# A change to a kernel

A Trainium2 kernel in Tile. Each change is traced through the code before it is run; then its result is given, and at the end why.

## The inputs

From the reference program:

~~~python
D_MODEL = 1024
BATCH = 1
SEQ = 256
DEPTH = 2
CONV_CH = D_MODEL // 2
CONV_WIDTH = 31
SB_HEADS = 8
SB_HEAD_DIM = 64
SB_WIDTH = SB_HEADS * SB_HEAD_DIM
Q_BLOCK = 128
EV_IN = 2 * CONV_CH + 3 * SB_WIDTH
EV_OUT_IN = CONV_CH + SB_WIDTH
LRU_WIDTH = D_MODEL
LRU_BLOCKS = 8
LRU_BLOCK_SIZE = LRU_WIDTH // LRU_BLOCKS
LRU_CONV_WIDTH = 4
LRU_C = 8.0
N_GROUPS = 4
EXPERTS_PER_GROUP = 4
N_EXPERTS = N_GROUPS * EXPERTS_PER_GROUP
TOP_K = 2
GROUP_SCORE_K = 2
D_FF_EXPERT = 512
MOE_BLOCK = 128
N_EVEN = (DEPTH + 1) // 2
N_ODD = DEPTH // 2
EPS = 1e-6
GRID_W = 64
CTX_LEN = 256
HEAD_DIM = 64
BLOCK = 128
WINDOW = 128
A_HEADS = 4
A_KV_HEADS = 2
B_HEADS = 4
B_KV_HEADS = 2
C_HEADS = 8
C_Q_RANK = 256
C_KV_RANK = 128
C_NOPE_DIM = 64
C_ROPE_DIM = 32
C_V_DIM = 64
D_MIX = (A_HEADS + B_HEADS) * HEAD_DIM + C_HEADS * C_V_DIM
D_FF = 4 * D_MODEL
ROPE_THETA = 10000.0
NORM_EPS = 1e-6
NEG_INF = -1e30
DEEPNORM_ALPHA = (2 * DEPTH) ** 0.25
DEEPNORM_BETA = (8 * DEPTH) ** -0.25
def setup_inputs(seed=0):
    out = dict(first_inputs(seed))
    for name, value in second_inputs(seed + 1).items():
        if name != "x":
            out[name + "_2"] = value
    return out
def setup_inputs(seed=0):
    import zlib
    import numpy as np
    out = dict(_drawn_inputs(seed))
    spreads = {}
    factors = {'ev_dw_b': 3.266,
     'ev_ln_g': 3.429,
     'ev_ln_b': 5.492,
     'ev_q_g': 2.865,
     'ev_k_g': 4.342,
     'od_conv_b': 2.675,
     'od_rg_b': 8.0,
     'od_ig_b': 4.665,
     'ctx_2': 6.501,
     'c_ctx_2': 2.748,
     'b_mod_2': 7.107,
     'sink_a_2': 64.0,
     'q_norm_b_2': 8.0,
     'k_norm_b_2': 8.0,
     'mla_q_norm_2': 8.0,
     'mla_kv_norm_2': 8.0,
     'w_uq_2': 5.377,
     'w_uk_2': 5.838}
    for name, (base, spread) in spreads.items():
        noise = np.random.default_rng([zlib.crc32(name.encode()), seed]).standard_normal(out[name].shape)
        drawn = base * np.exp(spread * noise) if base else spread * noise
        out[name] = __import__('jax').numpy.asarray(drawn.astype(out[name].dtype))
    for name, factor in factors.items():
        out[name] = (out[name] * factor).astype(out[name].dtype)
    return out
~~~

## The kernel

This version passes the check below. Parts that the changes do not touch are left out, as marked.

~~~python
import math
from contextlib import ExitStack, contextmanager
import numpy as np
import concourse.bacc as bacc
import concourse.bass as bass
import concourse.tile as tile
from concourse import mybir
from concourse.bass_utils import run_bass_kernel_spmd
F32 = mybir.dt.float32
F32R = mybir.dt.float32r
BF16 = mybir.dt.bfloat16
I32 = mybir.dt.int32
AF = mybir.ActivationFunctionType
OP = mybir.AluOpType
AX = mybir.AxisListType
PSUM = bass.MemoryType.PSUM
# ... lines 17 to 23 stand in the diff
BIG = 1e30
def _t8(v):
    v = np.asarray(v)
    return np.ascontiguousarray(v.reshape(-1, 128).T)
def _strips(w):
    w = np.asarray(w)
    k, n = w.shape
    return w.reshape(k // 128, 128, n // 128, 128).transpose(2, 1, 0, 3)
def _consts():
    c = {}
    i = np.arange(128)
    c["ident"] = np.eye(128)
# ... lines 36 to 51 left out
    def tab(rd):
# ... lines 53 to 57 left out
        a = np.concatenate([row[:, None] * inv, col[:, None] * inv], axis=-1).astype(np.float32)
# ... lines 59 to 75 left out
    c["iota"] = np.tile(i[None, :], (128, 1)).astype(np.float32)
    c["lower"] = np.tile((i[None, :4] < i[:4, None]).reshape(1, 16), (128, 8))
    b1 = ("tri_incl", "tri_strict", "sb_mask", "selr", "iota", "lower")
    b2 = ("wm01", "wm10", "rot64", "rot32", "cos64", "sin64", "cos32", "sin32")
# ... lines 80 to 83 left out
def _params(a):
# ... lines 85 to 87 left out
    def rows(v):
        return np.tile(np.asarray(v).reshape(1, -1), (128, 1))
# ... lines 90 to 126 left out
def prep(a):
    a = {k: np.asarray(v) for k, v in a.items()}
    r = {}
    r["xT"] = a["x"][0].T.reshape(8, 128, S).transpose(1, 0, 2)
    r["cT"] = a["ctx_2"][0].T.reshape(8, 128, S).transpose(1, 0, 2)
    for i, g in enumerate(_consts()):
        r[f"cst{i}"] = np.concatenate([v for _, v in g], 1)
    r["pv"] = np.concatenate([v for _, v in _params(a)], 1)
    r["mod_w"] = a["mod_w"]
    r["w_mod2"] = a["w_mod_2"]
    ev = a["ev_in_w"][0]
    r["ev_in"] = _strips(ev[:, :2048])
    r["ev_v"] = ev[:, 2048:].reshape(4, 2, 128, 512).transpose(0, 2, 1, 3)
    r["ev_out"] = _strips(a["ev_out_w"][0]).reshape(8, 128, 2, 4, 128).transpose(2, 0, 1, 3, 4)
    r["od_in"] = _strips(a["od_in_w"][0])
    r["od_gate"] = np.stack([a["od_rg_w"][0], a["od_ig_w"][0]]).transpose(2, 0, 1, 3)
    r["od_out"] = _strips(a["od_out_w"][0])
    r["w1"], r["w3"], r["w2"] = a["ex_w1"], a["ex_w3"], a["ex_w2"]
    hp = [0, 2, 1, 3]
    def heads(w, n, order):
        return np.concatenate([w[..., h * n:(h + 1) * n] for h in order], -1)
    wi, vi, kr, uq, wo = [], [], [], [], []
    for l in range(2):
        w = a["w_in_2"][l]
        o = np.cumsum([0, 256, 128, 128, 256, 128, 128, 256, 128, 32])
        aq, ak, av, bq, bk, bv, cq, ckv, ckr = [w[:, o[i]:o[i + 1]] for i in range(9)]
        wi.append(_strips(np.concatenate([heads(aq, 64, hp), ak, heads(bq, 64, hp), bk, cq, ckv], 1)))
        vi.append(np.concatenate([av, bv], 1).reshape(2, 4, 128, 256).transpose(0, 2, 1, 3))
        kr.append(np.tile(ckr.reshape(8, 128, 1, 32), (1, 1, 4, 1)).transpose(1, 0, 2, 3).reshape(128, 1024))
        u = a["w_uq_2"][l].reshape(256, 8, 96)
        un = u[:, :, :64].reshape(256, 512)
        ur = u[:, :, 64:].reshape(256, 256)
        uq.append(_strips(np.concatenate([un, ur], 1)))
        q = a["w_out_2"][l]
        q = np.concatenate([q[64 * h:64 * h + 64] for h in (0, 2, 1, 3, 4, 6, 5, 7)] + [q[512:]], 0)
        wo.append(_strips(q))
    r["wi2"], r["vi2"], r["kr2"] = np.stack(wi), np.stack(vi), np.stack(kr)
    r["uq2"], r["wo2"] = np.stack(uq).transpose(0, 2, 1, 3, 4), np.stack(wo)
    r["ukv2"] = np.concatenate([a["w_uk_2"], a["w_uv_2"]], 2)
    r["fc1"] = np.stack([_strips(a["w_fc1_2"][l]) for l in range(2)])
    r["fc2"] = np.stack([np.stack([_strips(a["w_fc2_2"][l][1024 * q:1024 * q + 1024]) for q in range(4)])
                         for l in range(2)])
    return {k: np.ascontiguousarray(v) for k, v in r.items()}
def body(tc, A, out, co, po):
    nc = tc.nc
    V, G, T, SC, SY = nc.vector, nc.gpsimd, nc.tensor, nc.scalar, nc.sync
    RW = "tile"
    RAW, HL = 6, 3
    with ExitStack() as ctx:
        keep = ctx.enter_context(tc.tile_pool(name="keep", bufs=1))
        wp = ctx.enter_context(tc.tile_pool(name="wp", bufs=1))
        sm = ctx.enter_context(tc.tile_pool(name="sm", bufs=1))
        pools = []
        @contextmanager
        def phase(name, psum=True):
            with ExitStack() as st:
                a = st.enter_context(tc.tile_pool(name=name, bufs=1, reuse_waits=RW))
                b = st.enter_context(tc.tile_pool(name=name + "_p", bufs=1, space=PSUM, reuse_waits=RW)) if psum else pools[-1][1]
# ... lines 185 to 187 left out
        def ps(tag="L"):
            return pools[-1][1].tile([128, 512], F32, tag=tag, bufs=banks[tag], name="ps" + tag)
        banks = {}
        def U(dt=F32, name="u", bufs=1, pool=None):
            return (pool or pools[-1][0]).tile([128, 512], dt, tag=name, bufs=bufs, name=name)
        def K1(name, bufs=2, pool=None):
            return (pool or pools[-1][0]).tile([128, S], F32, tag=name, bufs=bufs, name=name)
        class Act:
            def __init__(self, n, w=S, dt=F32, name="a", bufs=None, pool=None):
                self.w, self.per = w, 512 // w
                m = -(-n // self.per)
                self.t = [U(dt, name, bufs or m, pool) for _ in range(m)]
            def __call__(self, k, a=0, b=None):
                o = (k % self.per) * self.w
                return self.t[k // self.per][:, o + a:o + (self.w if b is None else b)]
        po, npo = po
        pv = keep.tile([128, npo], F32, name="pv")
        xT = keep.tile([128, 8, S], F32, name="xT")
        cT = keep.tile([128, 8, S], F32, name="cT")
        SY.dma_start(out=pv, in_=A["pv"])
        ctile = {}
        def consts(i):
            if i:
                t = keep.tile([128, max(co[1][1], co[2][1])], F32, tag="cst", bufs=1, name="cst")
            else:
                t = keep.tile([128, co[0][1]], F32, name="cst0")
            SY.dma_start(out=t[:, :co[i][1]], in_=A[f"cst{i}"])
            for n, (o, w) in co[i][0].items():
                ctile[n] = (t, o, w)
        def C(n, a=None, b=None):
            t, o, w = ctile[n]
            return t[:, o + (a or 0):o + (w if b is None else b)]
        def Pv(n, a=None, b=None):
            o, w = po[n]
            return pv[:, o + (a or 0):o + (w if b is None else b)]
        ones = keep.tile([128, 128], F32, name="ones")
        V.memset(ones, 1.0)
        epst = keep.tile([128, 2], F32, name="epst")
# ... lines 226 to 230 left out
        nosync = mybir.DependencyInfo(mybir.DependencyClass.NoSync, mybir.DependencyReason.DATA)
        table = {"set": None, "load": None, "users": []}
        def tables(want):
            if table["set"] != want:
                before = table["users"] or [table["load"]] * bool(table["load"])
                ld = SC.preload_act_table_set(want).ins
                for u in before:
                    tc.add_manual_dep(ld, u, nosync, reason="table order")
                table.update(set=want, load=ld.name, users=[])
        def func(o, i, f, **kw):
            tables(sets[f])
            r = SC.activation(o, i, f, **kw).ins
            if table["load"]:
                tc.add_manual_dep(r, table["load"], nosync, reason="table order")
            table["users"].append(r.name)
        def new_block():
# ... lines 247 to 254 stand in the diff
                t = wp.tile([128, 1024], F32, tag="raw", bufs=RAW, name="raw")
            dst = t[:, :w] if sh is None else t[:, :w].rearrange("p (a b) -> p a b", a=sh)
            SY.dma_start(out=dst, in_=src)
            return t
        def sub(eng, o, a, hi):
            eng.tensor_sub(o, a, hi)
        def split_w(raw, pool=0, w=1024):
            turn[2] += 1
            q, b = (more[0], XH) if more and turn[2] % (HL + XH) >= HL else (wp, HL)
            hi = q.tile([128, 1024], F32R, tag="wh", bufs=b, name="wh")
            lo = q.tile([128, 1024], F32R, tag="wl", bufs=b, name="wl")
            SC.copy(hi[:, :w], raw[:, :w])
            turn[0] += pool
            g = turn[0] >= 10
            turn[0] %= 10
            sub(G if g else V, lo[:, :w], raw[:, :w], hi[:, :w].bitcast(F32))
            return hi, lo
        def split(hi, lo, src, eng=None):
            SC.copy(hi, src)
            sub(eng or V, lo, src, hi.bitcast(F32))
        def mm3(o, wh, wl, xh, xl, start, stop):
            T.matmul(o, lhsT=wh, rhs=xh, start=start, stop=False)
            T.matmul(o, lhsT=wl, rhs=xh, start=False, stop=False)
            T.matmul(o, lhsT=wh, rhs=xl, start=False, stop=stop)
        def linear(src, xh, xl, o, pool=0, nk=8, segs=None):
            wh, wl = split_w(load(src, nk, nk * 128), pool, nk * 128)
            for g in segs or [None]:
                og, ag = (o, ()) if g is None else (o[:, g[0]:g[1]], g)
                for k in range(nk):
                    c = slice(k * 128, k * 128 + 128)
                    mm3(og, wh[:, c], wl[:, c], xh(k, *ag), xl(k, *ag), k == 0, k == nk - 1)
        def cond_cols(parts, name):
            t = keep.tile([128, len(parts), 8], F32, name=name)
            for i, c in enumerate(parts):
                func(t[:, i, :], Pv(c), AF.Silu)
            w = 32 // len(parts)
            z = keep.tile([128, 8, 32], F32, name=name + "r")
# ... lines 292 to 294 left out
        def mod_steps(wsrc, l, g, cols, dst, bias, after=None):
# ... lines 296 to 341 left out
        def fill(n, anyway=False):
            if "M" not in banks and "ab" not in banks and not anyway:
                return
            for _ in range(min(n, len(queue))):
                queue.pop(0)[1]()
        def later(name, steps):
            queue.extend((name, f) for f in steps)
        def need(*names):
            last = max([i + 1 for i, q in enumerate(queue) if q[0] in names], default=0)
            fill(last)
# ... lines 352 to 354 left out
        def colsum(src, nk, w=S):
            if nk < 4:
                o = ps("X")
                for k in range(nk):
                    T.matmul(o[:, :w], lhsT=ones, rhs=src(k), start=k == 0, stop=k == nk - 1)
                return o[:, :w]
            p = ps("X")
            for k in range(nk):
                c = 32 * (k % 4)
                T.matmul(p[c:c + 32, :w], lhsT=ones[:, 0:32], rhs=src(k), start=k < 4, stop=k >= nk - 4)
            e = U(name="cs", bufs=2)
            SC.copy(e[:, :w], p[:, :w])
            o = ps("X")
            T.matmul(o[:, :w], lhsT=C("sum4"), rhs=e[:, :w], start=True, stop=True)
            return o[:, :w]
        def rstd_of(dst, o, n, ep=0):
            w = dst.shape[1]
            ev = EPS / ALPHA ** 2 if ep else EPS
            func(dst, o, AF.Ln, scale=1.0 / n, bias=epst[:, ep:ep + 1])
            func(dst, dst, AF.Exp, scale=-0.5)
            t = U(name="nr", bufs=2)[:, :w]
            SC.activation(t, dst, AF.Square)
# ... lines 377 to 384 stand in the diff
                else:
                    V.tensor_mul(sq(k), x[:, k, :], x[:, k, :])
            o = colsum(sq, 8)
            rs = K1("rs")
            rstd_of(rs, o, D)
            return rs
        modT = [keep.tile([128, 6, 1, 8], F32, name=f"modT{l}") for l in range(2)]
        gain = [keep.tile([128, 2, 8], F32, name=f"gain{l}") for l in range(2)]
        def mod1(l, g):
            def after():
                if g in (1, 4):
                    n = "mix_g" if g == 1 else "ffn_g"
                    V.scalar_tensor_tensor(gain[l][:, g // 3, :], modT[l][:, g, 0, :], 1.0, Pv(f"{n}{l}"),
                                           op0=OP.add, op1=OP.mult)
            return mod_steps(A["mod_w"], l, g, cond1, modT[l][:, g], Pv(f"mod_b{l}"), after)
        def m1(l, g):
            return modT[l][:, g, 0, :]
        def norm_split(x, l, hh, hl):
            rs = rms_of(x)
            sh = m1(l, 0)
            for k in range(8):
                t = K1("nt", 3)
                V.scalar_tensor_tensor(t, x[:, k, :], gain[l][:, 0, k:k + 1], rs, op0=OP.mult, op1=OP.mult)
                SC.activation(hh(k), t, AF.Identity, bias=sh[:, k:k + 1])
                V.scalar_tensor_tensor(hl(k), t, sh[:, k:k + 1], hh(k).bitcast(F32), op0=OP.add, op1=OP.subtract)
        def even_mixer():
            hh, hl = Act(8, S, F32R, "hh"), Act(8, S, F32R, "hl")
            norm_split(xT, 0, hh, hl)
            w = Pv("dw_w").rearrange("p (a b) -> p a b", a=4)
            NP = 1
            u, cv = Act(4, name="u"), Act(4, name="cv")
            def conv(s, eng):
                SC.activation(cv(s), u(s), AF.Identity, scale=w[:, s, 30:31], bias=Pv("dw_b")[:, s:s + 1])
                for t in range(1, 31):
                    if eng is G:
                        p = K1("cp")
                        G.tensor_mul(p[:, t:], u(s, 0, S - t), w[:, s, 30 - t:31 - t].to_broadcast([128, S - t]))
# ... lines 422 to 438 left out
            for j in range(4):
                wh, wl = split_w(load(A["ev_v"][j], 2))
                for i in range(2):
                    kc = 2 * j + i
# ... lines 443 to 453 left out
            def heads(j):
                for d, base, gn in ((q, 8, "q_g"), (k, 12, "k_g")):
                    o = ps()
                    linear(A["ev_in"][base + j], hh, hl, o[:, :S])
                    sq = K1("sqh")
                    SC.activation(sq, o[:, :S], AF.Square)
                    SC.copy(d(j), o[:, :S])
                    o2 = ps("X")
                    T.matmul(o2[:, :S], lhsT=C("blk64"), rhs=sq, start=True, stop=True)
                    rs = K1("rs")
# ... lines 464 to 466 left out
            def attention(j):
                oo = ps("O")
                wts = []
                for i in range(2):
# ... lines 471 to 474 left out
                    zz, ab = U(name="zz", bufs=4)[:, :384], U(name="ab", bufs=3)[:, :384]
# ... lines 476 to 508 left out
            for s in range(NP, 4):
# ... lines 510 to 513 left out
            sq = Act(4, name="sq4")
            for s in range(4):
                V.scalar_tensor_tensor(cv(s), o, -1.0 / 512, cv(s), op0=OP.mult, op1=OP.add)
                SC.activation(sq(s), cv(s), AF.Square)
            o = colsum(sq, 4)
            rs = K1("rs")
            rstd_of(rs, o, 512)
            for s in range(4):
                V.tensor_mul(cv(s), cv(s), rs)
            for s in range(4):
                func(cv(s), cv(s), AF.Silu, scale=Pv("ln_g")[:, s:s + 1], bias=Pv("ln_b")[:, s:s + 1])
            for s in range(4):
                split(ch(s), cl(s), cv(s))
            fill(4)
            out_half(0, ch, cl)
        def out_half(h, ch, cl):
            for n in range(8):
                o = ps()
                linear(A["ev_out"][h, n], lambda k: ch(4 * h + k), lambda k: cl(4 * h + k), o[:, :S], nk=4)
                V.scalar_tensor_tensor(xT[:, n, :], o[:, :S], m1(0, 2)[:, n:n + 1], xT[:, n, :], op0=OP.mult, op1=OP.add)
        def out_proj(src, ch, cl, l):
            need(("a", l, 2))
            for n in range(8):
                o = ps()
                linear(src[n], ch, cl, o[:, :S])
                V.scalar_tensor_tensor(xT[:, n, :], o[:, :S], m1(l, 2)[:, n:n + 1], xT[:, n, :], op0=OP.mult, op1=OP.add)
# ... lines 540 to 547 stand in the diff
            V.tensor_copy(rw32[:, :, 0:16], Pv("rw").rearrange("p (a b) -> p a b", a=8))
        def b2(n, dt=F32):
            return pools[-1][0].tile([128, 2, n], dt, tag=f"rt{n}_{dt}", bufs=8, name="rt")
        def router(xg, rs, sh):
            o = ps("X")
            for k in range(8):
                c = 32 * (k % 4)
                T.matmul(o[c:c + 32, :S], lhsT=rw32[:, k, :], rhs=xg(k), start=k < 4, stop=k >= 4)
            for k in range(8):
                c = 32 * (k % 4)
# ... lines 558 to 564 stand in the diff
                T.matmul(o2[:, 16 * m:16 * m + 16], lhsT=b, rhs=C("selr"), start=True, stop=False)
                T.matmul(o2[:, 16 * m:16 * m + 16], lhsT=e[:, m * 128:(m + 1) * 128], rhs=C("selr"), start=False, stop=True)
            sc = b2(16)
            func(sc, o2[:, 0:32].rearrange("p (m e) -> p m e", m=2), AF.Exp, scale=-1.0)
            V.tensor_scalar(sc, sc, 1.0, None, op0=OP.add)
            V.reciprocal(sc, sc)
            bi = b2(16)
            V.tensor_tensor(bi, sc, Pv("rb").unsqueeze(1).to_broadcast([128, 2, 16]), OP.add)
            f = lambda t: t.rearrange("p m g -> p (m g)")
            two = lambda t: t.rearrange("p m (g a) -> p (m g) a", a=2)
            def rank(v, n):
                t = pools[-1][0].tile([128, n, 2, 4], F32, tag=f"rk{n}", bufs=2, name="rk")
                g = n // 4
                me = v.rearrange("p (g a) -> p g a", a=4).unsqueeze(3).to_broadcast([128, g, 4, 4])
                ot = v.rearrange("p (g a) -> p g a", a=4).unsqueeze(2).to_broadcast([128, g, 4, 4])
                w = lambda i: t[:, :, i, :].rearrange("p (g a) b -> p g a b", a=4)
                V.tensor_tensor(w(1), ot, me, OP.is_equal)
                V.tensor_tensor(w(0), ot, me, OP.is_gt)
                V.tensor_tensor(w(1), w(1), C("lower", 0, 4 * n).rearrange("p (g a b) -> p g a b", a=4, b=4), OP.mult)
                r = pools[-1][0].tile([128, n], F32, tag=f"rr{n}", bufs=2, name="rr")
                V.tensor_reduce(r, t.rearrange("p n i b -> p n (i b)"), axis=AX.X, op=OP.add)
                return r
            h = rank(f(bi), 32)
            mk = b2(16)
            V.tensor_scalar(f(mk), h, 2.0, None, op0=OP.is_lt)
            tp = b2(16)
            V.tensor_tensor(tp, bi, mk, OP.mult)
            gs = b2(4)
            V.tensor_reduce(f(gs), f(tp).rearrange("p (g a) -> p g a", a=4), axis=AX.X, op=OP.add)
            sg = rank(f(gs), 8)
# ... lines 595 to 644 stand in the diff
                            first = True
# ... lines 646 to 667 stand in the diff
                    oy = [ps("Y"), ps("Y")]
                    for k in range(4):
                        for h in range(2):
# ... lines 671 to 693 stand in the diff
            th = [[U(F32R, "th", 4) for _ in range(2)] for _ in range(2)]
            tl = [[U(F32R, "tl", 4) for _ in range(2)] for _ in range(2)]
            for m in range(2):
                for h in range(2):
                    o = ps("Y")
# ... lines 699 to 813 stand in the diff
        def lam_setup():
            lam = Pv("lam")
            e, t, z2, cl = [sm.tile([128, 8], F32, tag="lam", bufs=4, name="lam") for _ in range(4)]
            SC.activation(e, lam, AF.Abs)
            func(e, e, AF.Exp, scale=-1.0)
            V.tensor_scalar(t, e, 2.0, None, op0=OP.add)
            V.reciprocal(t, t)
            V.tensor_mul(e, e, t)
            V.tensor_mul(z2, e, e)
            V.memset(t, 1.0 / 15)
            for q in (13, 11, 9, 7, 5, 3, 1):
# ... lines 825 to 830 left out
        def odd_mixer():
            assert not any(q[0] in (("a", 1, 0), ("a", 1, 1)) for q in queue)
            hh, hl = Act(8, S, F32R, "hh"), Act(8, S, F32R, "hl")
            norm_split(xT, 1, hh, hl)
            xc, r, ix, u = Act(8, name="xc"), Act(8, name="r"), Act(8, name="ix"), Act(8, name="uu")
            y = Act(8, name="sq")
            w = Pv("cv_w").rearrange("p (a b) -> p a b", a=8)
            gw = [[U(name="gw", bufs=4) for _ in range(2)] for _ in range(2)]
            for q in range(2):
                for h in range(2):
                    SY.dma_start(out=gw[q][h].rearrange("p (a b) -> p a b", a=4), in_=A["od_gate"][:, q, 4 * h:4 * h + 4])
            for s in range(8):
                o = ps()
                linear(A["od_in"][8 + s], hh, hl, o[:, :S])
# ... lines 845 to 887 left out
        def modulate(l, g, hh, hl, s, bp, ks=range(8)):
            a, b = s * S, s * S + S
            for k in ks:
                t = K1("hm", 2, bp)
                sc, sh = mod2T[l][:, g + 1, s, k:k + 1], mod2T[l][:, g, s, k:k + 1]
# ... lines 893 to 901 left out
        def whole_norm(l, nm, s, then=None):
            x = src2[s]
            o = colsum(lambda k: x[:, k, :], 8)
            sq = Act(8, name="sq")
# ... lines 906 to 909 left out
            rs = K1("rs")
# ... lines 911 to 918 left out
        def layer_norm(l, nm, s, then=None):
# ... lines 920 to 930 left out
                o = ps("X")
# ... lines 932 to 935 left out
            def after(k):
# ... lines 937 to 942 left out
                sq = st["sq"]
# ... lines 944 to 956 left out
                if k == 7:
                    o2, e = total(st["p"])
                    o3 = ps("X")
# ... lines 960 to 986 left out
            o = ps("X")
# ... lines 988 to 992 left out
        def head_norm(d, o, gname, n):
            sq = U(name="nr", bufs=2)
            SC.activation(sq[:, :n], o[:, :n], AF.Square)
            o2 = ps("X")
            T.matmul(o2[:, :n], lhsT=C("blk64"), rhs=sq[:, :n], start=True, stop=True)
            rs = U(name="rsn", bufs=2)
# ... lines 999 to 1010 left out
                        o = ps("S")
# ... lines 1012 to 1033 left out
                        o2 = ps("T")
# ... lines 1035 to 1045 left out
        def mixer2(l, bp, hs):
# ... lines 1047 to 1055 left out
            first = [(), (2, 0), (2, 0, 1)][0]
# ... lines 1057 to 1100 left out
                def f(i, q0, k0, o):
                    r = slice(64 * i, 64 * i + 64)
                    mm3(o, q[j][0][r, q0:q0 + 128], q[j][1][r, q0:q0 + 128], kk[0][r, k0:512], kk[1][r, k0:512], True, True)
                return f
            def low_q():
                cq, sq = [], []
# ... lines 1107 to 1114 left out
                rs = U(name="rsn", bufs=2)
# ... lines 1116 to 1122 left out
            def low_k():
                o = lin(8, 512)
                t, sq = [U(name="tm", bufs=3) for _ in range(2)]
# ... lines 1126 to 1128 left out
                rs = U(name="rsn", bufs=2)
# ... lines 1130 to 1149 left out
            if l == 0:
# ... lines 1151 to 1161 left out
                kc = rotary_k()
            else:
# ... lines 1164 to 1171 left out
                kc = rotary_k()
# ... lines 1173 to 1189 left out
            for jr in range(2):
# ... lines 1191 to 1195 left out
                for j in (2 * jr, 2 * jr + 1):
                    kk = kc[2 * (j % 2):2 * (j % 2) + 2]
# ... lines 1198 to 1210 left out
                    def f(i, q0, k0, o, kk=kk, qc=qc):
                        T.matmul(o, lhsT=qc[i][0:96, q0:q0 + 128], rhs=kk[i][0:96, k0:512], start=True, stop=True)
# ... lines 1213 to 1242 left out
        def mlp2(l, hh, hl, bp):
# ... lines 1244 to 1246 left out
            for q in range(4):
# ... lines 1248 to 1253 left out
                gs = [(U(F32R, "gh", 16), U(F32R, "gl", 8) if n < 4 else U(F32R, "o", 8, bp)) for n in range(8)]
# ... lines 1255 to 1291 left out
        with tc.tile_pool(name="wx", bufs=1) as wx:
            more.append(wx)
            with phase("ev"):
                banks.clear(); banks.update(L=3, X=1, Z=2, O=1, M=1)
                first = mod1(0, 0) + mod1(0, 1)
# ... lines 1297 to 1326 left out
        with ExitStack() as st:
            bp = st.enter_context(tc.tile_pool(name="b2", bufs=1, reuse_waits=RW))
# ... lines 1329 to 1349 left out
~~~

## The check

Each version is built for the chip and then run in the instruction-level simulator with its race detector on. The run must end, and the outputs must be finite and agree with the reference within bounds. A version can fail by a data race, a semaphore race, a deadlock, NaN or inf, wrong values, a read of memory that it has not written, or a refusal by the build. The simulator fills memory that was never written with NaN and refuses most reads of bytes that still belong to an earlier tile. Tile gives a tile its slot at its first write; tiles of one tag take their slots in the order in which the code first writes them, while other ready work may be reordered; a deadlock over slots is found when the kernel is built.

## Change 1, to the kernel above

~~~diff
--- before.py
+++ after.py
@@ -17,7 +17,9 @@
 S = 256
 D = 1024
 NE = 16
-CAP = 128
+PASSES = [[0], [1], [2, 3], [4, 5], [6, 7], [8, 9, 10, 11], [12, 13, 14, 15]]
+GROUPS = [[0, 1], [2, 3], [4, 5, 6]]
+CAPS = [128 // len(p) for p in PASSES for _ in p]
 ALPHA = 4.0 ** 0.25
 EPS = 1e-6
 NEG = -1e30
@@ -247,8 +249,15 @@
             t = sm.tile([128, 1], F32, tag="pin", bufs=2, name="pin")
             table.update(load=SC.copy(t, xT[:, 0, 0:1]).ins.name, users=[])
         turn, more, XR, XH = [0, -1, -1], [], 5, 1
+        deep = [None]
         def load(src, sh=None, w=1024):
             turn[1] += 1
+            if deep[0]:
+                pool, tag, n = deep[0][turn[1] % len(deep[0])]
+                t = pool.tile([128, 1024], F32 if tag == "raw" else F32R, tag=tag, bufs=n, name=tag)
+                t = t if tag == "raw" else t.bitcast(F32)
+                d = SY.dma_start(out=t[:, :w] if sh is None else t[:, :w].rearrange("p (a b) -> p a b", a=sh), in_=src)
+                return t, d.ins.name
             if more and turn[1] % (RAW + XR) >= RAW:
                 t = more[0].tile([128, 1024], F32, tag="raw", bufs=XR, name="raw")
             else:
@@ -377,8 +386,8 @@
             V.scalar_tensor_tensor(t, o, n * ev, t, op0=OP.add, op1=OP.mult)
             V.tensor_scalar(t, t, -0.5 / n, 1.5, op0=OP.mult, op1=OP.add)
             V.tensor_mul(dst, dst, t)
-        def rms_of(x, name="sq", bufs=None):
-            sq = Act(8, name=name, bufs=bufs)
+        def rms_of(x, sq=None):
+            sq = sq or Act(8, name="sq")
             for k in range(8):
                 if k % 2:
                     SC.activation(sq(k), x[:, k, :], AF.Square)
@@ -540,8 +549,13 @@
         tris = keep.tile([128, 128], BF16, name="tris")
         oneb = keep.tile([128, 128], BF16, name="oneb")
         rw32 = keep.tile([128, 8, 32], F32, name="rw32")
-        XB = 7
+        rooms = keep.tile([128, 5, 4], F32, name="rooms")
+        landed = mybir.DependencyInfo(mybir.DependencyClass.Sync, mybir.DependencyReason.DATA)
         def moe_setup():
+            V.memset(rooms, 0.0)
+            for n in (1, 2, 4):
+                for i in range(n):
+                    V.memset(rooms[128 // n * i:128 // n * (i + 1), n, i:i + 1], 1.0)
             V.memset(oneb, 1.0)
             V.tensor_copy(tris, C("tri_strict"))
             V.memset(rw32, 0.0)
@@ -558,7 +572,7 @@
                 T.matmul(o[c:c + 32, S:S + 1], lhsT=rw32[:, k, :], rhs=sh[:, k:k + 1], start=k < 4, stop=k >= 4)
             b = pools[-1][0].tile([128, 128], F32, tag="shb", bufs=1, name="shb")
             SC.copy(b, o[:, S:S + 1].to_broadcast([128, 128]))
-            e = K1("lg")
+            e = K1("lg", 1)
             V.tensor_mul(e, o[:, :S], rs)
             o2 = ps("X")
             for m in range(2):
@@ -595,50 +609,82 @@
             V.tensor_scalar(sg, sg, 0.0, None, op0=OP.is_equal)
             V.tensor_tensor(f(mk).rearrange("p (g a) -> p g a", a=4), f(mk).rearrange("p (g a) -> p g a", a=4),
                             sg.unsqueeze(2).to_broadcast([128, 8, 4]), OP.mult)
-            mp, mb = b2(8), b2(8, BF16)
-            V.tensor_tensor(f(mp), two(mk)[:, :, 0], two(mk)[:, :, 1], OP.max)
-            V.tensor_copy(mb, mp)
+            mb = b2(16, BF16)
+            V.tensor_copy(mb, mk)
             o3 = ps("X")
-            T.matmul(o3[:, 0:8], lhsT=tris, rhs=mb[:, 0, :], start=True, stop=True)
-            T.matmul(o3[:, 8:16], lhsT=tris, rhs=mb[:, 1, :], start=True, stop=False)
-            T.matmul(o3[:, 8:16], lhsT=oneb, rhs=mb[:, 0, :], start=False, stop=True)
-            T.matmul(o3[:, 16:24], lhsT=oneb, rhs=mb[:, 0, :], start=True, stop=False)
-            T.matmul(o3[:, 16:24], lhsT=oneb, rhs=mb[:, 1, :], start=False, stop=True)
-            slot, off = b2(8), b2(8)
-            V.tensor_scalar(off, mp, -1.0, 1000.0, op0=OP.add, op1=OP.mult)
-            V.tensor_tensor(slot, o3[:, 0:16].rearrange("p (m e) -> p m e", m=2), mp, OP.mult)
+            T.matmul(o3[:, 32:48], lhsT=oneb, rhs=mb[:, 0, :], start=True, stop=False)
+            T.matmul(o3[:, 32:48], lhsT=oneb, rhs=mb[:, 1, :], start=False, stop=True)
+            T.matmul(o3[:, 0:16], lhsT=tris, rhs=mb[:, 0, :], start=True, stop=True)
+            T.matmul(o3[:, 16:32], lhsT=tris, rhs=mb[:, 1, :], start=True, stop=False)
+            T.matmul(o3[:, 16:32], lhsT=oneb, rhs=mb[:, 0, :], start=False, stop=True)
+            i16 = C("iota", 0, 16)
+            a16 = lambda t: t.unsqueeze(2).to_broadcast([128, 16, 16])
+            o16 = lambda t: t.unsqueeze(1).to_broadcast([128, 16, 16])
+            big = lambda: pools[-1][0].tile([128, 2, 16, 16], F32, tag="pm", bufs=2, name="pm")
+            one = lambda n: sm.tile([128, 16], F32, tag=n, bufs=2, name=n)
+            key, rk, ids = one("key"), one("rkc"), one("ids")
+            V.scalar_tensor_tensor(key, o3[:, 32:48], 16.0, i16, op0=OP.mult, op1=OP.subtract)
+            t = big()
+            V.tensor_tensor(t[:, 0], o16(key), a16(key), OP.is_gt)
+            V.tensor_reduce(rk, t[:, 0], axis=AX.X, op=OP.add)
+            pm = big()
+            V.tensor_tensor(pm[:, 0], o16(rk), a16(i16), OP.is_equal)
+            V.tensor_tensor(pm[:, 1], pm[:, 0], o16(i16), OP.mult)
+            V.tensor_reduce(ids, pm[:, 1], axis=AX.X, op=OP.add)
+            idi = sm.tile([128, 16], I32, tag="idi", bufs=2, name="idi")
+            V.tensor_copy(idi, ids)
+            slot, off = b2(16), b2(16)
+            V.tensor_scalar(off, mk, -1.0, 1000.0, op0=OP.add, op1=OP.mult)
+            V.tensor_tensor(slot, o3[:, 0:32].rearrange("p (m e) -> p m e", m=2), mk, OP.mult)
             V.tensor_tensor(slot, slot, off, OP.add)
-            mxc = sm.tile([128, 1], F32, tag="mxc", bufs=2, name="mxc")
-            V.tensor_reduce(mxc, o3[:, 16:24], axis=AX.X, op=OP.max)
+            def ranked(v):
+                r, t = b2(16), big()
+                for m in range(2):
+                    V.tensor_tensor(t[:, m], pm[:, 0], o16(v[:, m, :]), OP.mult)
+                V.tensor_reduce(r.rearrange("p m r -> p (m r)"), t.rearrange("p m r e -> p (m r) e"), axis=AX.X, op=OP.add)
+                return r
+            sr = ranked(slot)
             gt = b2(16)
             V.tensor_tensor(gt, sc, mk, OP.mult)
             den = b2(1)
             V.tensor_reduce(den, gt, axis=AX.X, op=OP.add)
             V.reciprocal(den, den)
             V.tensor_tensor(gt, gt, den.to_broadcast([128, 2, 16]), OP.mult)
-            return gt, slot, mxc
-        def overflow(l, th, tl, gt, slot, mxc):
+            gr = ranked(gt)
+            cap, mxc = one("cap"), sm.tile([128, 1], F32, tag="mxc", bufs=2, name="mxc")
+            V.memset(cap, float(CAPS[-1]))
+            for r in range(1, NE):
+                if CAPS[r] < CAPS[r - 1]:
+                    V.tensor_scalar(key, rk, float(r), float(CAPS[r - 1] - CAPS[r]), op0=OP.is_lt, op1=OP.mult)
+                    V.tensor_add(cap, cap, key)
+            V.tensor_sub(key, o3[:, 32:48], cap)
+            V.tensor_reduce(mxc, key, axis=AX.X, op=OP.max)
+            V.tensor_scalar(mxc, mxc, 0.0, None, op0=OP.max)
+            return gt, slot, gr, sr, idi, cap, mxc
+        def wide3(n):
+            sh = {"P": [128, 2, 384], "PT": [128, 3, S], "xg": [128, 8, 384]}[n]
+            return pools[-1][0].tile(sh, F32 if n == "xg" else F32R, tag=n, bufs=2, name=n)
+        def overflow(l, th, tl, gt, slot, cap, mxc):
             mi = sm.tile([128, 1], I32, tag="mxi", bufs=2, name="mxi")
             V.tensor_copy(mi, mxc)
             ET = mybir.EngineType
             n = nc.values_load(mi[0:1, 0:1], engines=[ET.PE, ET.Activation, ET.DVE, ET.Pool], min_val=0, max_val=S)
-            buf = lambda: U(F32R, "xl", XB).bitcast(F32)
-            with tc.If(n > CAP):
-                sl2 = b2(8)
-                V.tensor_scalar(sl2, slot, -float(CAP), None, op0=OP.add)
+            buf = lambda: U(F32R, "yh", 4).bitcast(F32)
+            with tc.If(n > 0):
+                sl2 = b2(16)
+                V.tensor_tensor(sl2, slot, cap.unsqueeze(1).to_broadcast([128, 2, 16]), OP.subtract)
                 for e in range(NE):
-                    P, PT = U(F32R, "P", 2), U(F32R, "PT", 2)
+                    P, PT, xg = wide3("P"), wide3("PT"), wide3("xg")
                     for m in range(2):
-                        V.tensor_scalar(P[:, m * 128:m * 128 + 128], C("iota"), sl2[:, m, e // 2:e // 2 + 1], None, op0=OP.is_equal)
+                        V.tensor_scalar(P[:, m, :128], C("iota"), sl2[:, m, e:e + 1], None, op0=OP.is_equal)
                     o, o2 = ps("X"), ps("T")
                     for m in range(2):
-                        pm = P[:, m * 128:m * 128 + 128]
+                        pm = P[:, m, :128]
                         T.transpose(o[:, m * 128:m * 128 + 128], pm.bitcast(F32), C("ident"))
                         T.matmul(o2[:, 0:1], lhsT=pm.bitcast(F32), rhs=gt[:, m, e:e + 1], start=m == 0, stop=m == 1)
-                    SC.copy(PT[:, :S].bitcast(F32), o[:, :S])
+                    SC.copy(PT[:, 0, :].bitcast(F32), o[:, :S])
                     gs = sm.tile([128, 1], F32, tag="ogs", bufs=2, name="ogs")
                     V.tensor_copy(gs, o2[:, 0:1])
-                    xg = Act(8, 128, F32, "xh", XB)
                     for h in range(2):
                         o = ps("X")
                         for k in range(4):
@@ -646,22 +692,22 @@
                             for src in (th, tl):
                                 for m in range(2):
                                     T.matmul(o[:, k * 128:k * 128 + 128], lhsT=src[m][h][:, k * 128:k * 128 + 128],
-                                             rhs=P[:, m * 128:m * 128 + 128], start=first, stop=src is tl and m == 1)
+                                             rhs=P[:, m, :128], start=first, stop=src is tl and m == 1)
                                     first = False
-                        SC.copy(xg.t[h], o)
+                        SC.copy(xg[:, 4 * h:4 * h + 4, :128], o.rearrange("p (a b) -> p a b", a=4))
                     oa, ob = ps("ab"), ps("ab")
                     for w, o in ((A["w1"], oa), (A["w3"], ob)):
                         for j in range(8):
                             r = buf()
                             G.dma_start(out=r, in_=w[l, e, j * 128:(j + 1) * 128, :])
-                            T.matmul(o, lhsT=xg(j), rhs=r, start=j == 0, stop=j == 7)
-                    ea, sa = U(name="ah", bufs=2), U(name="sa", bufs=2)
+                            T.matmul(o, lhsT=xg[:, j, :128], rhs=r, start=j == 0, stop=j == 7)
+                    ea, sa = U(F32R, "yl", 4).bitcast(F32), U(name="sa", bufs=2)
                     SC.activation(ea, oa, AF.Exp, scale=-1.0)
                     V.tensor_scalar(ea, ea, 1.0, None, op0=OP.add)
                     V.reciprocal(ea, ea)
                     V.tensor_mul(sa, ea, oa)
                     V.tensor_mul(sa, sa, ob)
-                    o, at = ps("T"), U(name="al", bufs=2)
+                    o, at = ps("T"), U(name="at", bufs=2)
                     for k in range(4):
                         T.transpose(o[:, 128 * k:128 * k + 128], sa[:, 128 * k:128 * k + 128], C("ident"))
                     SC.copy(at, o)
@@ -671,23 +717,24 @@
                             r = buf()
                             G.dma_start(out=r, in_=A["w2"][l, e, k * 128:(k + 1) * 128, h * 512:(h + 1) * 512])
                             T.matmul(oy[h], lhsT=at[:, k * 128:k * 128 + 128], rhs=r, start=k == 0, stop=k == 3)
-                    y = [U(name="yh", bufs=4) for _ in range(2)]
+                    y = [U(F32R, "yl", 4).bitcast(F32) for _ in range(2)]
                     for h in range(2):
                         SC.activation(y[h], oy[h], AF.Copy, scale=gs[:, 0:1])
                     for k in range(8):
                         o = ps("X")
-                        T.matmul(o[:, :S], lhsT=y[k // 4][:, (k % 4) * 128:(k % 4) * 128 + 128], rhs=PT[:, :S].bitcast(F32),
+                        T.matmul(o[:, :S], lhsT=y[k // 4][:, (k % 4) * 128:(k % 4) * 128 + 128], rhs=PT[:, 0, :].bitcast(F32),
                                  start=True, stop=True)
                         V.scalar_tensor_tensor(xT[:, k, :], o[:, :S], m1(l, 5)[:, k:k + 1], xT[:, k, :],
                                                op0=OP.mult, op1=OP.add)
         def moe(l):
             need(("a", l, 3), ("a", l, 4))
             tables(sets[AF.Exp])
-            hf = Act(8, S, F32, "xl", XB)
+            hft, sqt = wide3("xg"), wide3("xg")
+            hf = lambda k, a=0, b=S: hft[:, k, a:b]
             for k in range(8):
                 SC.activation(hf(k), xT[:, k, :], AF.Copy, scale=gain[l][:, 1, k:k + 1])
-            rs = rms_of(xT, "xh", XB)
-            gt, slot, mxc = router(hf, rs, m1(l, 3))
+            rs = rms_of(xT, lambda k: sqt[:, k, :S])
+            gt, slot, gr, sr, idi, cap, mxc = router(hf, rs, m1(l, 3))
             for k in range(8):
                 (G if k < 2 else V).tensor_mul(hf(k), hf(k), rs)
                 SC.activation(hf(k), hf(k), AF.Identity, bias=m1(l, 3)[:, k:k + 1])
@@ -699,115 +746,114 @@
                     for k in range(4):
                         T.transpose(o[:, 128 * k:128 * k + 128], hf(4 * h + k, m * 128, m * 128 + 128), C("ident"))
                     split(th[m][h], tl[m][h], o)
-            gh, gl = b2(16), b2(16)
-            ghl = sm.tile([128, 2, 16, 2], F32R, tag="ghl", bufs=2, name="ghl")
-            SC.copy(ghl[:, :, :, 0], gt)
-            V.tensor_sub(ghl[:, :, :, 1], gt, ghl[:, :, :, 0].bitcast(F32))
             fill(20 if l == 0 else 20)
             need(("a", l, 5), *[("b", 0, g) for g in range(2 * l)])
             settle()
+            ids = [nc.values_load(idi[0:1, r:r + 1], engines=[mybir.EngineType.SP], min_val=0, max_val=NE - 1)
+                   for r in range(NE)]
+            wide = lambda p: 128 // len(PASSES[p])
             def prep(g):
-                P, PT = U(F32R, "P", 2), U(F32R, "PT", 2)
-                P = P.rearrange("p (m i s) -> p m i s", m=2, i=2)
-                for m in range(2):
-                    for i in range(2):
-                        V.tensor_scalar(P[:, m, i, :], C("iota"), slot[:, m, 2 * g + i:2 * g + i + 1], None, op0=OP.is_equal)
-                xh, xl = Act(8, S, F32R, "xh", XB), Act(8, S, F32R, "xl", XB)
-                bk = ["X", "Y", "X", "Y", "ab", "X", "Y", "X"] if g == 0 and 0 else ["X"] * 8
-                for k in range(0, 8, 2):
-                    for src, dst in ((th, xh), (tl, xl)):
-                        o = ps(bk.pop())
-                        for kk in range(2):
-                            for m in range(2):
-                                c = (k + kk) % 4 * 128
-                                T.matmul(o[:, 256 * kk:256 * kk + 256], lhsT=src[m][k // 4][:, c:c + 128],
-                                         rhs=P[:, m].rearrange("p a b -> p (a b)"), start=m == 0, stop=m == 1)
-                        (V.tensor_copy if g == 0 and src is tl and 1 else SC.copy)(dst.t[k // 2], o)
-                o = ps("X")
-                for i in range(2):
+                ps_ = GROUPS[g]
+                n = 128 * len(ps_)
+                P, PT, xg = wide3("P"), wide3("PT"), wide3("xg")
+                for i, p in enumerate(ps_):
+                    w = wide(p)
+                    for q, r in enumerate(PASSES[p]):
+                        for m in range(2):
+                            V.tensor_scalar(P[:, m, 128 * i + w * q:128 * i + w * q + w], C("iota", 0, w),
+                                            sr[:, m, r:r + 1], None, op0=OP.is_equal)
+                step = 512 // n
+                for k in range(0, 8, step):
+                    o = ps("X")
+                    for kk in range(step):
+                        c = (k + kk) % 4 * 128
+                        for j, (src, m) in enumerate([(th, 0), (th, 1), (tl, 0), (tl, 1)]):
+                            T.matmul(o[:, n * kk:n * kk + n], lhsT=src[m][(k + kk) // 4][:, c:c + 128], rhs=P[:, m, :n],
+                                     start=j == 0, stop=j == 3)
+                    src = o[:, :n * step].rearrange("p (a b) -> p a b", a=step)
+                    (SC.copy if k // step % 2 else V.tensor_copy)(xg[:, k:k + step, :n], src)
+                gs = []
+                for i, p in enumerate(ps_):
+                    o = ps("X")
                     for m in range(2):
-                        T.transpose(o[:, i * S + m * 128:i * S + m * 128 + 128], P[:, m, i, :].bitcast(F32), C("ident"))
-                SC.copy(PT, o)
-                o = ps("X")
-                for i in range(2):
-                    e = 4 * g + 2 * i
+                        T.transpose(o[:, m * 128:m * 128 + 128], P[:, m, 128 * i:128 * i + 128].bitcast(F32), C("ident"))
+                    a, b = PASSES[p][0], PASSES[p][-1] + 1
                     for m in range(2):
-                        T.matmul(o[:, 4 * i:4 * i + 4], lhsT=P[:, m, i, :], rhs=ghl[:, m, e:e + 2, :].rearrange("p e c -> p (e c)"),
+                        T.matmul(o[:, S:S + b - a], lhsT=P[:, m, 128 * i:128 * i + 128].bitcast(F32), rhs=gr[:, m, a:b],
                                  start=m == 0, stop=m == 1)
-                gs = sm.tile([128, 4], F32, tag="gs", bufs=4, name="gs")
-                V.tensor_reduce(gs, o[:, 0:8].rearrange("p (i c) -> p i c", c=2), axis=AX.X, op=OP.add)
-                return xh, xl, PT, gs
-            def up_(e, pr):
-                xh, xl, _, gs = pr
-                c = (e % 4 // 2 * 128, e % 4 // 2 * 128 + 128)
+                    SC.copy(PT[:, i, :], o[:, :S])
+                    t = sm.tile([128, 4], F32, tag="gsq", bufs=2, name="gsq")
+                    g1 = sm.tile([128, 1], F32, tag="gs", bufs=6, name="gs")
+                    V.tensor_tensor(t[:, :b - a], o[:, S:S + b - a], rooms[:, b - a, :b - a], OP.mult)
+                    V.tensor_reduce(g1, t[:, :b - a], axis=AX.X, op=OP.add)
+                    gs.append(g1)
+                return {p: (xg[:, :, 128 * i:128 * i + 128], PT[:, i, :], gs[i]) for i, p in enumerate(ps_)}
+            def tiles(p, loads, units):
+                w = wide(p)
+                for n, (o, x, c, first, last) in enumerate(units):
+                    for i in range(len(loads)):
+                        r = T.matmul(o[w * i:w * i + w, :], lhsT=x[:, w * i:w * i + w], rhs=loads[i][0][:, c:c + 512],
+                                     start=first, stop=last)
+                        if n == 0 and i == 0:
+                            for _, d in loads[1:]:
+                                tc.add_manual_dep(r.ins, d, landed, reason="side by side")
+            def up_(p, pr):
+                xg, _, gs = pr
                 oa, ob = ps("ab"), ps("ab")
                 for w, o in ((A["w1"], oa), (A["w3"], ob)):
                     for j in range(4):
-                        wh, wl = split_w(load(w[l, e, j * 256:(j + 1) * 256, :].rearrange("(a p) n -> p a n", p=128), 2), 0)
-                        for q in range(2):
-                            kc = 2 * j + q
-                            a, b = wh[:, q * 512:(q + 1) * 512], wl[:, q * 512:(q + 1) * 512]
-                            T.matmul(o, lhsT=xh(kc, *c), rhs=a, start=kc == 0, stop=False)
-                            T.matmul(o, lhsT=xl(kc, *c), rhs=a, start=False, stop=False)
-                            T.matmul(o, lhsT=xh(kc, *c), rhs=b, start=False, stop=kc == 7)
+                        ls = [load(w[l][bass.ds(ids[r], 1), j * 256:(j + 1) * 256, :].rearrange("o (a p) n -> p (o a) n", p=128), 2)
+                              for r in PASSES[p]]
+                        tiles(p, ls, [(o, xg[:, 2 * j + q, :], q * 512, j + q == 0, j + q == 4) for q in range(2)])
                 sa = U(name="sa", bufs=2)
                 func(sa, oa, AF.Silu)
-                V.scalar_tensor_tensor(sa, sa, gs[:, e % 4:e % 4 + 1], ob, op0=OP.mult, op1=OP.mult)
+                V.scalar_tensor_tensor(sa, sa, gs, ob, op0=OP.mult, op1=OP.mult)
                 o = ps("T")
                 for k in range(4):
                     T.transpose(o[:, 128 * k:128 * k + 128], sa[:, 128 * k:128 * k + 128], C("ident"))
-                ah, al = U(F32R, "ah", 2), U(F32R, "al", 2)
-                split(ah, al, o)
-                return ah, al
-            def down(e, aa, oy):
-                ah, al = aa
-                if oy is None:
-                    oy = [ps("Y"), ps("Y")]
+                at = U(name="at", bufs=2)
+                V.tensor_copy(at, o)
+                return at
+            def down(p, at):
+                oy = [ps("Y"), ps("Y")]
                 for k in range(4):
-                    wh, wl = split_w(load(A["w2"][l, e, k * 128:(k + 1) * 128, :]))
-                    kk = slice(128 * k, 128 * k + 128)
-                    for n in range(2):
-                        a, b = wh[:, n * 512:(n + 1) * 512], wl[:, n * 512:(n + 1) * 512]
-                        T.matmul(oy[n], lhsT=ah[:, kk], rhs=a, start=e % 2 + k == 0, stop=False)
-                        T.matmul(oy[n], lhsT=al[:, kk], rhs=a, start=False, stop=False)
-                        T.matmul(oy[n], lhsT=ah[:, kk], rhs=b, start=False, stop=e % 2 == 1 and k == 3)
-                return oy
-            def rows(oy):
+                    ls = [load(A["w2"][l][bass.ds(ids[r], 1), k * 128:(k + 1) * 128, :].rearrange("o p n -> p (o n)"))
+                          for r in PASSES[p]]
+                    tiles(p, ls, [(oy[n], at[:, 128 * k:128 * k + 128], n * 512, k == 0, k == 3) for n in range(2)])
                 y = []
                 for n in range(2):
                     yh, yl = U(F32R, "yh", 4), U(F32R, "yl", 4)
                     split(yh, yl, oy[n])
                     y.append((yh, yl))
                 return y
-            def combine(pr, ys):
-                PT = pr[2]
+            def combine(todo):
                 for k in range(0, 8, 2):
                     o = ps("X")
                     for kk in range(2):
                         c = (k + kk) % 4 * 128
-                        for i in ys:
-                            for h in range(2):
-                                T.matmul(o[:, 256 * kk:256 * kk + 256], lhsT=ys[i][k // 4][h][:, c:c + 128],
-                                         rhs=PT[:, i * S:i * S + S], start=i == min(ys) and h == 0, stop=i == max(ys) and h == 1)
+                        t = [(y[k // 4][h][:, c:c + 128], PT) for PT, y in todo for h in range(2)]
+                        for i, (a, b) in enumerate(t):
+                            T.matmul(o[:, 256 * kk:256 * kk + 256], lhsT=a, rhs=b, start=i == 0, stop=i == len(t) - 1)
                     for kk in range(2):
                         V.scalar_tensor_tensor(xT[:, k + kk, :], o[:, 256 * kk:256 * kk + 256], m1(l, 5)[:, k + kk:k + kk + 1],
                                                xT[:, k + kk, :], op0=OP.mult, op1=OP.add)
-            pr, aa, ys, oy = {0: prep(0)}, {}, {}, None
-            for e in range(NE + 1):
-                if e < NE:
-                    aa[e] = up_(e, pr[e // 4])
-                if e % 4 == 1 and e // 4 + 1 < NE // 4:
-                    pr[e // 4 + 1] = prep(e // 4 + 1)
-                if e:
-                    oy = down(e - 1, aa.pop(e - 1), oy)
-                    if e % 2 == 0:
-                        ys[e // 2 % 2 ^ 1] = rows(oy)
-                        oy = None
-                    if e % 4 == 0 or e == NE - 2:
-                        combine(pr[(e - 1) // 4], ys)
-                        ys = {}
+            deep[0] = [(wp, "raw", RAW)] * RAW + [(more[0], "raw", XR)] * XR + \
+                [(q, t, n) for q, n in ((wp, HL), (more[0], XH)) for t in ("wh", "wl") for _ in range(n)]
+            pr, at, todo, groups = prep(0), {}, [], list(range(1, len(GROUPS)))
+            NP = len(PASSES)
+            for p in range(NP + 1):
+                if p < NP:
+                    at[p] = up_(p, pr[p])
+                    if groups and p + 1 == GROUPS[groups[0]][0] - 1 or groups and p + 1 == GROUPS[groups[0]][0]:
+                        pr.update(prep(groups.pop(0)))
+                if p:
+                    todo.append((pr[p - 1][1], down(p - 1, at.pop(p - 1))))
+                    if len(todo) == 2 or p == NP:
+                        combine(todo)
+                        todo = []
+            deep[0] = None
             tables(sets[AF.Exp])
-            overflow(l, th, tl, gt, slot, mxc)
+            overflow(l, th, tl, gt, slot, cap, mxc)
             new_block()
         clam = keep.tile([128, 8], F32, name="clam")
         nclam = keep.tile([128, 8], F32, name="nclam")
~~~

### Trace

1. Hunks in order.
 - `PASSES`, `GROUPS`, `CAPS` replace `CAP`.
 - `load` gains a `deep` path over tags raw, wh and wl, returning (tile, DMA name).
 - `rms_of` takes an accessor.
 - `rooms` [128,5,4] and `landed` are added.
 - "lg" drops to 1 slot.
 - The router works per expert and adds ranks (`pm` 2 slots, `key`, `rkc`, `ids`, `idi`, `cap`).
 - `wide3` gives P, PT and xg two slots each.
 - Overflow uses yh, yl, P, PT and xg.
 - `moe` is rewritten: dynamic-index loads, column-tiled `tiles`, and a new schedule of `up_`, `prep`, `down`, `combine`.

2. CAPS. Pass lengths 1,1,2,2,2,4,4 sum to 16. CAPS is 128,128, eight times or fewer of 64, then 32: three passes of two give six 64s, and two passes of four give eight 32s, so 2+6+8 = 16. This matches `NE`.

3. Ranks. `key` = 16·count − e is distinct for e = 0..15. `t[:,0]` compares `o16(key)` (last axis) with `a16(key)` (middle), so `rk[a]` counts larger keys, a permutation of 0..15. `pm[:,0][r,e]` is rk[e]==r, and `ids[r]` sums e. `cap` starts at 32, adds 32 where rk<8 and 64 where rk<2, giving 32, 64 and 128. This agrees with CAPS.

4. Bits in `o3`. The counts at columns 32:48 are finished first. Then 0:16 runs as one matmul, and 16:32 runs start then accumulate with no start in between. A start clears bits in the whole bank, not data (the Trainium skill, PSUM page), so no open group loses its bits.

5. Tag "pm", 2 slots. First `t`, then `pm`, then a `t` in each `ranked`. Does the second `ranked` need the slot that `pm` holds? Slots come from a free pool, and the first `ranked` tile is released after its reduce, so that slot serves. Closed. The rt16 float tag in the router: sc, bi, mk, tp, slot, off, sr, gt, gr is nine tiles over eight slots; `sc` was last read by `gt`, before `gr`, so it fits.

6. `rooms`: written in `moe_setup` by a zero memset, then ones at starts 0; 0,64; 0,32,64,96. Reads are `rooms[:, b - a, :b - a]` with b−a in 1,2,4. All are written.

7. `tiles`. For w=32 the outputs begin at 0,32,64,96 and for w=64 at 0,64. Each column tile starts its own quadrants, so `start=first` clears only those bits. Different column tiles may use one bank on disjoint partitions. The added dependencies on `loads[1:]` point at DMAs traced earlier. The `up_` flags: j+q==0 only at the first unit and j+q==4 only at j=3, q=1. Is another j+q==4 possible? j is at most 3 and q at most 1, so no.

8. Deep loads. The list has 6+5+3+3+1+1 = 19 entries, matching the slots per tag. Four side-by-side loads of 19 never exhaust a tag. F32R tiles are written and read through an F32 bitcast. Whether `more` still holds wx at the call is in left-out lines.

9. Slots of P, PT and xg. xg order: hft, sqt, group 0, group 1, group 2. hft is last read by the transposes and sqt by colsum, both ahead of group 0 and 1. Growth against the removed xh, xl, ah, al, P and PT (44 KiB) is 24+6+6+4+4 = 44 KiB for xg, P, PT, pm and at, so space is about level.

10. The schedule by hand.
 - Before the loop, `prep(0)` takes the first PT.
 - p=0: `up_(0)`; `GROUPS[1][0]` is 2 and p+1 = 1 = 2−1, so `prep(1)` takes the second PT.
 - p=1: `up_(1)`; groups is [2], `GROUPS[2][0]` is 4 and p+1 = 2 matches neither 3 nor 4. Then `down(0)`, and todo has 1 entry.
 - p=2: `up_(2)`; p+1 = 3 matches, so `prep(2)` takes a third PT. Only afterwards does `down(1)` make todo 2 long, and `combine` reads `PT` of passes 0 and 1.
 Group 0's PT is thus read after the third PT is first written in the code, with "bufs=2".

11. Does the group 0 PT come free anyway? Its release waits for the matmuls of that `combine`. Group 1's PT serves passes 2 and 3, combined later still, so neither slot is free for `prep(2)`. The first `SC.copy(PT[:, i, :], o[:, :S])` of `prep(2)` waits for that `combine`. Other ready work can be reordered past it, so `down(1)` can proceed through Y, and the question moves to the banks `combine` needs.

12. Tag X. `prep(2)` has n = 384, step = 1: eight X tiles for xg, each evacuated freely. Then i=0,1,2 each take an X tile whose reader is a blocked copy into PT. Those tiles stay held. The first `o = ps("X")` of `combine` comes after them in the code and so must be first written after them. It needs a fourth X bank.

13. How many X banks are there? `banks` for this phase is left out. PSUM has eight. `down` keeps two Y tiles open across k, so Y≥2; T needs at least one; `up_` draws ab in pairs. With ab=2, X is at most 3. The three held tiles then fill X (with X=2, already the second stalls the third), and `combine` can never write. Its matmuls free PT, PT frees the copies, and the copies free X: a cycle. Only ab=1 with X=4 would escape it.

14. Is it the same in the last trips? Nothing is prepared after p=2. The combines at p=4, 6 and 7 are unobstructed. yh and yl at four slots hold two passes, freed by each `combine`.

15. Overflow: `n > 0` uses `mxc` clamped at 0. yh serves as the weight buffer, and yl gives ea then two y tiles, within four. P, PT and xg are taken after all groups are done. No second fault appears.

16. Weighing: ranks, flags, column tiles and masks hold up. The one fault is the third PT ahead of group 0's combine, which closes a cycle with the X banks whenever X is at most three. It does not depend on the data, and it would be found when the kernel is built. The forecast is a deadlock, with the left-out bank counts as the doubt.

Verdict before the run: it deadlocks (chance of passing: 27 in 100).

### Result

The version deadlocked.

~~~text
DeadlockException: Deadlock detected!
Tile cst_12360 (needed by I-12361, InstDMACopy from kernel.py::216) is waiting for a slot of tag 'cst' (without tag= or offset=, a tile's tag is its name) of pool 'keep' (bufs=1); all of that tag's slots are held by cst_139.
Tile PT_2920 (needed by I-2995, InstTensorCopy from kernel.py::784) is waiting for a slot of tag 'PT' (without tag= or offset=, a tile's tag is its name) of pool 'moe0' (bufs=2); all of that tag's slots are held by PT_2591, PT_2703.
Tile psX_3010 (needed by I-3011, InstMatmult from kernel.py::779) is waiting for a slot of tag 'X' of pool 'moe0_p' (bufs=2); all of that tag's slots are held by psX_2990, psX_3000.
Tile yh_3200 (needed by I-3202, InstTensorCopy from kernel.py::282) is waiting for a slot of tag 'yh' (without tag= or offset=, a tile's tag is its name) of pool 'moe0' (bufs=4); all of that tag's slots are held by yh_2835, yh_2839, yh_3038, yh_3042.
Tile psY_3284 (needed by I-3290, InstMatmult from kernel.py::795) is waiting for a slot of tag 'Y' of pool 'moe0_p' (bufs=2); all of that tag's slots are held by psY_3166, psY_3167.
Tile raw_3410 (needed by I-3411, InstDMACopy from kernel.py::259) is waiting for a slot of tag 'raw' (without tag= or offset=, a tile's tag is its name) of pool 'wx' (bufs=5); all of that tag's slots are held by raw_3286, raw_3288, raw_3294, raw_3296, raw_3302.
If the tiles on a line above must be live at the same time, raise bufs= for their tag or give some of them another tag.
  line 1391, in kernel: with tile.TileContext(nc) as tc:
~~~

## Trying a fix

Steps 10 to 13 found it: `PT_2920` is group 2's, behind `PT_2591` and `PT_2703` of groups 0 and 1. X has two banks, so `psX_3010` already waits inside `prep(2)`. The repair must trace the first `combine` before `prep(2)`; reordering needs no space.

~~~diff
--- before.py
+++ after.py
@@ -845,6 +845,4 @@
                 if p < NP:
                     at[p] = up_(p, pr[p])
-                    if groups and p + 1 == GROUPS[groups[0]][0] - 1 or groups and p + 1 == GROUPS[groups[0]][0]:
-                        pr.update(prep(groups.pop(0)))
                 if p:
                     todo.append((pr[p - 1][1], down(p - 1, at.pop(p - 1))))
@@ -852,4 +850,6 @@
                         combine(todo)
                         todo = []
+                if groups and p + 1 == GROUPS[groups[0]][0] - 1 or groups and p + 1 == GROUPS[groups[0]][0]:
+                    pr.update(prep(groups.pop(0)))
             deep[0] = None
             tables(sets[AF.Exp])
~~~

At p=2 the order becomes `up_(2)`, `down(1)`, `combine`, `prep(2)`, so both readers of group 0's PT stand before the third PT. Group 2 is still ready before `up_(4)`, and `prep(1)` keeps its place. The xg slot it takes was last read by earlier passes. No tile is added. The doubt is what the deadlock hid: sixteen loaded indices on SP and the side-by-side dependencies. Chance of passing: 74 in 100.

The patched version passed the check.

The run confirms that no slot deadlock is left and that the space and the sixteen indices on SP pass the check; the patched version was not run on a chip. The patch cures the fault with all of change 1 kept. It gives up preparing group 2 ahead of `down(1)` and the first `combine` in the code. The "must" in the text before the run is too strong: a third PT slot, 3 KiB per partition, would also break the cycle and keep the early `prep(2)`, but it is untested.

## Why change 1 failed

The rule, stated under "The check", is that tiles of one tag are first written in code order. A tile that needs a full tag's slot must therefore not stand ahead of the last reader that frees it, if that reader's own tiles queue behind it.

Before the change, `prep(e // 4 + 1)` ran at `e % 4 == 1` and the combine of a group at `e % 4 == 0`, so group g was combined before group g+2 was prepared, and two PT slots were enough.

On a chip. The build stops while the instructions are being ordered, so no program exists and nothing reaches a chip.

The trace in hindsight. The forecast was right. Step 10 decided it by running the loop to p=2; steps 11 and 12 closed the cycle through the X tiles. Step 13 rested on the left-out `banks` line and bounded X at three from eight banks; the message settles it at two, so the stall comes one tile earlier, as that step allowed. The doubts of the forecast beyond the deadlock did not come true: the patched version passed with only the order of the loop changed. Step 8 left open whether `more` still held wx; the message shows raw tiles in pool wx.

To carry over. When a software-pipelined loop prepares groups ahead, run the condition by hand and count, for each tag, the tiles first written before the last reader of the oldest one, including the PSUM tiles stuck behind a copy into the full tag.
